# A change to a kernel

A Trainium2 kernel in raw Bass. Each change is traced through the code before it is run; then its result is given, and at the end why.

## The inputs

From the reference program:

~~~python
D_MODEL = 2048
BATCH = 1
SEQ = 256
DEPTH = 1
DN_HEADS = 8
DN_DK = 128
DN_DV = 128
CONV_W = 4
RET_HEADS = 8
RET_DK = 64
RET_DV = 128
CHUNK = 64
ROPE_BASE = 10000.0
N_KEYS = 128
N_EXPERTS = N_KEYS * N_KEYS
PK_HEADS = 8
PK_DQ = 256
PK_TOPK = 16
TOK_BLOCK = 128
PLE_DIM = 256
EPS = 1e-6
DN_QK = DN_HEADS * DN_DK
DN_V = DN_HEADS * DN_DV
CONV_CH = 2 * DN_QK + DN_V
RET_QK = RET_HEADS * RET_DK
RET_V = RET_HEADS * RET_DV
D_MIX = DN_V + RET_V
SPLIT_SIZES = (CONV_CH, DN_V, DN_HEADS, DN_HEADS, RET_QK, RET_QK, RET_V, RET_V)
IN_COLS = CONV_CH + DN_V + 2 * DN_HEADS + 2 * RET_QK + 2 * RET_V
kernel_name = "hybrid_deltanet_retention_peer_block"
_drawn_inputs = setup_inputs
def setup_inputs(seed: int = 0) -> dict:
    key = jax.random.key(seed)
    ks = jax.random.split(key, 24)
    f32 = jnp.float32
    def nrm(k, shape, scale):
        return jax.random.normal(k, shape, f32) * scale
    def gain(k, shape):
        return 1.0 + 0.02 * jax.random.normal(k, shape, f32)
    L = DEPTH
    x = nrm(ks[0], (BATCH, SEQ, D_MODEL), 1.0)
    p = nrm(ks[1], (L, BATCH, SEQ, PLE_DIM), 1.0)
    positions = (jax.random.randint(ks[2], (BATCH, 1), 0, 1024, dtype=jnp.int32)
                 + jnp.arange(SEQ, dtype=jnp.int32)[None, :])
    norm_mix = gain(ks[3], (L, D_MODEL))
    w_in = nrm(ks[4], (L, D_MODEL, IN_COLS), D_MODEL ** -0.5)
    conv_w = nrm(ks[5], (L, CONV_CH, CONV_W), CONV_W ** -0.5)
    a_log = jnp.log(jax.random.uniform(ks[6], (L, DN_HEADS), f32, 1.0, 16.0))
    dt = jnp.exp(jax.random.uniform(ks[7], (L, DN_HEADS), f32, math.log(1e-3), math.log(1e-1)))
    dt_bias = dt + jnp.log(-jnp.expm1(-dt))
    dn_norm = gain(ks[8], (L, DN_DV))
    ret_gn_w = gain(ks[9], (L, RET_V))
    ret_gn_b = nrm(ks[10], (L, RET_V), 0.02)
    w_out = nrm(ks[11], (L, D_MIX, D_MODEL), D_MIX ** -0.5)
    norm_ffn = gain(ks[12], (L, D_MODEL))
    w_pq = nrm(ks[13], (L, D_MODEL, PK_HEADS * PK_DQ), D_MODEL ** -0.5)
    sub_keys = nrm(ks[14], (L, PK_HEADS, 2, N_KEYS, PK_DQ // 2), (PK_DQ // 2) ** -0.5)
    expert_u = nrm(ks[15], (L, N_EXPERTS, D_MODEL), D_MODEL ** -0.5)
    expert_v = nrm(ks[16], (L, N_EXPERTS, D_MODEL), PK_HEADS ** -0.5)
    norm_ple = gain(ks[17], (L, D_MODEL))
    w_ple_gate = nrm(ks[18], (L, D_MODEL, D_MODEL), D_MODEL ** -0.5)
    w_ple_proj = nrm(ks[19], (L, PLE_DIM, D_MODEL), PLE_DIM ** -0.5)
    norm_final = gain(ks[20], (D_MODEL,))
    return {"x": x, "p": p, "positions": positions, "norm_mix": norm_mix, "w_in": w_in,
            "conv_w": conv_w, "a_log": a_log, "dt_bias": dt_bias, "dn_norm": dn_norm,
            "ret_gn_w": ret_gn_w, "ret_gn_b": ret_gn_b, "w_out": w_out, "norm_ffn": norm_ffn,
            "w_pq": w_pq, "sub_keys": sub_keys, "expert_u": expert_u, "expert_v": expert_v,
            "norm_ple": norm_ple, "w_ple_gate": w_ple_gate, "w_ple_proj": w_ple_proj,
            "norm_final": norm_final}
def setup_inputs(seed=0):
    import zlib
    import numpy as np
    out = dict(_drawn_inputs(seed))
    spreads = {}
    factors = {'dn_norm': 11.183,
     'ret_gn_w': 11.174,
     'ret_gn_b': 11.436,
     'norm_ffn': 7.489,
     'norm_ple': 64.0,
     'norm_final': 8.27}
    for name, (base, spread) in spreads.items():
        noise = np.random.default_rng([zlib.crc32(name.encode()), seed]).standard_normal(out[name].shape)
        drawn = base * np.exp(spread * noise) if base else spread * noise
        out[name] = __import__('jax').numpy.asarray(drawn.astype(out[name].dtype))
    for name, factor in factors.items():
        out[name] = (out[name] * factor).astype(out[name].dtype)
    return out
~~~

## The kernel

This version passes the check below. Parts that the changes do not touch are left out, as marked.

~~~python
from contextlib import ExitStack
import numpy as np
import concourse.bass as bass
from concourse import mybir
F32 = mybir.dt.float32
F32R = mybir.dt.float32r
BF16 = mybir.dt.bfloat16
I32 = mybir.dt.int32
U32 = mybir.dt.uint32
ALU = mybir.AluOpType
ACT = mybir.ActivationFunctionType
AX_X = mybir.AxisListType.X
ds = bass.ds
P = 128
SEQ = 256
TB = SEQ // P
D = 2048
DC = D // P
DN_HEADS, DK = 8, 128
RET_HEADS, RET_DK, RET_DV = 8, 64, 128
HALF = RET_DK // 2
CONV_CH = 3 * DN_HEADS * DK
# ... lines 23 to 28 left out
EPS = 1e-6
# ... lines 30 to 34 left out
GATE_TILES = 4
WEIGH_TILES = WEIGH_UNITS * UNIT_TILES + GATE_TILES
WEIGH_ROUNDS = WEIGH_TILES // 4
LAST_WEIGH = WEIGH_TILES * (WEIGHINGS - 1) + GATE_TILES
SPREAD = 512
G_CHUNKS = 4
G_BLOCKS = N_KEYS // G_CHUNKS
TWO_PI = 6.283185307179586
# ... lines 43 to 48 stand in the diff
U_BANK = 6
TILE = 1024
RAW = 4
SPLIT = 2
CONV_CHUNKS = CONV_CH // P
RQK_CHUNKS = 2 * RET_HEADS * RET_DK // P
IN_CHUNKS = CONV_CHUNKS + RQK_CHUNKS
ROW_GROUPS = 6
T_ROW = 2 * IN_CHUNKS
FEW = 32
# ... lines 59 to 64 left out
AB_ROUND = IN_CHUNKS // 2 - 2
T_OUT = T_ROW + 8 * ROW_GROUPS
# ... lines 67 to 74 left out
TAKEN_OUT = IN_CHUNKS + ROW_GROUPS + D // 512
# ... lines 76 to 78 left out
C_IDENT, C_IOTA, C_INVF = 0, 128, 256
# ... lines 80 to 82 left out
C_NEGA = C_LEVEL + LEVELS * P
C_NEGD = C_NEGA + P
C_RETD = C_NEGD + P
C_MIX = C_RETD + RET_HEADS * 3 * P
def shape_consts():
    i = np.arange(P)
    keep = np.zeros((P, C_KEEP), np.float32)
    keep[:, C_IDENT:C_IDENT + P] = np.eye(P)
# ... lines 91 to 96 left out
    for level in range(LEVELS):
# ... lines 98 to 109 left out
def build(nc, x, w_in_cols, w_in_rows, w_ab, w_out, w_pq, expert_u, u_table, v_table, w_gate, w_ple, p_t,
          positions, norm_ffn, keep_c, mix_c, norm_cols, conv_cols, sub_keys_t, ab_cols, dn_norm, ret_gn_w,
          ret_gn_b, norm_final, out, h_spill, gate_map, few_picks, few_scales):
    with ExitStack() as ctx:
        def sb(name, shape, dt=F32):
            return ctx.enter_context(nc.sbuf_tensor(name, shape, dt))
        def sem(name):
            return ctx.enter_context(nc.semaphore(name))
        arena = sb("arena", [P, CHUNKS * SEQ])
# ... lines 119 to 136 left out
        ps = ctx.enter_context(nc.psum_tensor("ps", [P, 8, 512], F32))
        ident = keep[:, C_IDENT:C_IDENT + P]
# ... lines 139 to 148 left out
        def region(start, *shape):
            n = int(np.prod(shape))
            v = arena[:, start:start + n]
            if len(shape) == 1:
                return v
            names = "abcd"[:len(shape)]
            return v.rearrange("p (" + " ".join(names) + ") -> p " + " ".join(names),
                               **dict(zip(names[1:], shape[1:])))
# ... lines 157 to 169 left out
        mixed = region(28672, TB, D)
# ... lines 171 to 195 left out
        def rest_tile(dve, n, slot, use, first=False):
# ... lines 197 to 199 left out
            dve.tensor_tensor(lo[:, use, :], raw[:, slot, :], hi[:, use, :].bitcast(F32),
                              ALU.subtract).then_inc(lo_ready, 1)
# ... lines 202 to 257 left out
        def dve_scale(dve, n, parts, summed):
# ... lines 259 to 264 left out
            dve.tensor_scalar(stat[:, 10:12], sums, 1.0 / D, EPS, ALU.mult, ALU.add).then_inc(mean_ready, 1)
# ... lines 266 to 280 left out
        def pe_turn_half(pe, rows_ap, half):
            for b in range(4):
                for k in range(4):
                    d, tb = 8 * half + 2 * b + k // 2, k % 2
                    mm = pe.transpose(ps[:, 4 - 4 * half + b, k * P:(k + 1) * P], rows_ap[:, tb, d * P:(d + 1) * P], ident)
                mm.then_inc(turned, 1)
        def pe_turn(pe, rows_ap, scaled=True):
            for b in range(8):
                for k in range(4):
                    d, tb = 2 * b + k // 2, k % 2
                    o, r = ps[:, b, k * P:(k + 1) * P], rows_ap[:, tb, d * P:(d + 1) * P]
                    if scaled:
                        mm = pe.matmul(o, r, diag[:, tb], start=True, stop=True)
                    else:
                        mm = pe.transpose(o, r, ident)
# ... lines 296 to 302 left out
        def dve_turn(dve, turn, w, half=None):
            for d in half_range(half):
                dve.wait_ge(act_hi_ready, DC * turn + 2 * (d // 2) + 2)
                src = turned_rows(d, half)
                dve.scalar_tensor_tensor(act_lo[:, d, :], src, 1.0 if w is None else ncol[:, w, d:d + 1],
                                         act_hi[:, d, :].bitcast(F32), ALU.mult, ALU.subtract).then_inc(act_lo_ready, 1)
# ... lines 309 to 311 left out
        taken, ab_copied, selector_ready = sem("taken"), sem("ab_copied"), sem("selector_ready")
# ... lines 313 to 316 left out
        ret_scores, ret_masked, ret_out = sem("ret_scores"), sem("ret_masked"), sem("ret_out")
        ret_copied, ret_centered, ret_squared = sem("ret_copied"), sem("ret_centered"), sem("ret_squared")
        ret_var, ret_root = sem("ret_var"), sem("ret_root")
        qk_squared, qk_summed, qk_root, qk_normed = (sem("qk_squared"), sem("qk_summed"), sem("qk_root"),
                                                     sem("qk_normed"))
        gate_in, gate_exp, gate_ln_in, gate_ln = sem("gate_in"), sem("gate_exp"), sem("gate_ln_in"), sem("gate_ln")
        decay_row, decay_col, decay_cols_ready = sem("decay_row"), sem("decay_col"), sem("decay_cols_ready")
        decay_exp = sem("decay_exp")
        decay_spread, expo_ready, decays_ready = sem("decay_spread"), sem("expo_ready"), sem("decays_ready")
        kv_turned, k_rows, v_rows = sem("kv_turned"), sem("k_rows"), sem("v_rows")
        kk_done, att_done, att_used = sem("kk_done"), sem("att_done"), sem("att_used")
        blocks_ready = sem("blocks_ready")
        inner_done, inner_copied, outer_done, inv_updated = (sem("inner_done"), sem("inner_copied"),
                                                             sem("outer_done"), sem("inv_updated"))
        rhs_ready, new_done, new_copied = sem("rhs_ready"), sem("new_done"), sem("new_copied")
        kd_ready, state_done, state_copied = sem("kd_ready"), sem("state_done"), sem("state_copied")
        from_state, q_state, q_state_copied = sem("from_state"), sem("q_state"), sem("q_state_copied")
# ... lines 334 to 345 stand in the diff
        blocks = region(6144, 4, 4, P)
        expo_a = region(6144, 4, 4, P)
        expo_d = region(14336, 4, 4, P)
        att = expo_d
        inner = region(25600, 4, 4, P)
        k_row = region(4096, 4, 4, P)
        v_row = [region(27648, 2, 4, P), region(13312, 2, 4, P)]
# ... lines 353 to 359 left out
        gcol = gate_t[:, 0:80].rearrange("p (b c) -> p b c", b=2)
# ... lines 361 to 365 left out
        ret_stat = gate_t[:, 176:176 + 64].rearrange("p (s b h) -> p s b h", s=4, b=2)
# ... lines 367 to 413 left out
        psg = ps[:].rearrange("p b (j n) -> p b j n", j=4)
# ... lines 415 to 419 left out
        level_mask = mixc[:, 0:LEVELS * P].rearrange("p (l n) -> p l n", l=LEVELS)
        ret_decay = mixc[:, C_RETD:].rearrange("p (h n) -> p h n", h=RET_HEADS)
        one_c, eps_c = one[:, 0:1], one[:, 1:2]
        trig_k, trig_p = region(6144, SEQ), region(6400, SEQ)
        def channel(what, g, j):
            b = g // 2
            return qkv[:, 8 * what + 4 * (g % 2) + j, b * P:(b + 1) * P]
# ... lines 427 to 447 left out
        def take_ple(dve, g):
            dve.wait_ge(lo_used, T_PLE + g + 1)
            dve.tensor_copy(ple[:, :, 512 * g:512 * (g + 1)],
                            ps[:, 2 - 2 * (g % 2):4 - 2 * (g % 2), :]).then_inc(taken, 1)
# ... lines 452 to 457 left out
        def _(sp):
# ... lines 459 to 473 left out
            sp.dma_start(gate_map.rearrange("(p a f) o -> p a (f o)", p=P, f=SPREAD),
                         zeros.unsqueeze(1).broadcast_to([P, CHUNKS * MANY // SPREAD, SPREAD])).then_inc(map_cleared, 16)
# ... lines 476 to 509 left out
        def _(act):
# ... lines 511 to 520 left out
            def silu_chunk(c, parity):
                hold(act, "act", convolved, c + 1)
                act.activation(qkv[:, ds(c, 1), :], conv_y[:, parity:parity + 1, :], ACT.Silu).then_inc(silu_done, 1)
# ... lines 524 to 533 left out
            with act.Fori(1, CONV_CHUNKS // 4) as i:
# ... lines 535 to 539 left out
            act.dma_start(mixed[:, 0, 0:1024], ret_gn_w.partition_broadcast(P)).then_inc(consts_landed, 16)
            act.dma_start(mixed[:, 1, 0:1024], ret_gn_b.partition_broadcast(P)).then_inc(consts_landed, 16)
            act.dma_start(pos_i, positions.partition_broadcast(P)).then_inc(consts_landed, 16)
            with act.Fori(CONV_CHUNKS // 4, CONV_CHUNKS // 2) as i:
# ... lines 544 to 547 left out
            with act.Fori(CONV_CHUNKS // 2 + 1, AB_ROUND + 1) as i:
# ... lines 549 to 551 left out
            with act.Fori(AB_ROUND + 1, IN_CHUNKS // 2) as i:
# ... lines 553 to 570 left out
            with act.Fori(0, 8) as p:
                for k in range(4):
                    round_tile(act, *tile_at(T_ROW + 16, p, 4, k))
                    if k == 0:
                        act.activation(squares, qkv2[:, ds(p, 1), :].rearrange("p a n -> p (a n)"),
                                       ACT.Square).then_inc(qk_squared, 1)
                    if k == 2:
                        act.wait_ge(qk_summed, p + 1)
                        act.activation(roots, ps[:, 5, :], ACT.Sqrt, bias=eps_c).then_inc(qk_root, 1)
            act.wait_ge(decay_cols_ready, 1)
# ... lines 581 to 588 stand in the diff
                    e = act.activation(expo_d[:, g, j], expo_d[:, g, j], ACT.Exp, bias=neg_g[:, g // 2, h:h + 1])
                e.then_inc(decays_ready, 1)
            act.wait_ge(taken, IN_CHUNKS + ROW_GROUPS)
            act.activation(rows[:, 0:2], rows[:, 0:2], ACT.Silu).then_inc(rows_silu, 1)
            act.activation(rows[:, 4:6], rows[:, 4:6], ACT.Silu).then_inc(rows_silu, 1)
            def k_to_rows(b):
                for g in range(2):
                    act.wait_ge(kv_turned, 4 * b + 2 * g + 1)
                    act.activation(k_row[:, 2 * b + g], psg[:, 2 * g], ACT.Copy).then_inc(k_rows, 1)
            k_to_rows(0)
            for tb in range(TB):
# ... lines 600 to 617 stand in the diff
                e = act.activation(k_dec[:, j // 4, j % 4], k_row[:, j // 4, j % 4], ACT.Copy, scale=end_dec[:, j:j + 1])
            e.then_inc(kd_ready, 1)
            for g in range(2):
                act.wait_ge(state_done, g + 1)
                act.activation(state[:, g], psg[:, 4 + g], ACT.Copy).then_inc(state_copied, 1)
            for g in range(2):
                act.wait_ge(q_state, g + 1)
                for j in range(4):
                    h = 4 * g + j
                    e = act.activation(q_out[:, g, j], psg[:, 2 + g, j], ACT.Copy, scale=exp_g[:, 1, h:h + 1])
# ... lines 628 to 645 left out
            def square_group(g, before):
                act.wait_ge(taken, before + g + 1)
# ... lines 648 to 662 left out
            def copy_scores(q):
                for tb in range(TB):
                    act.wait_ge(scores_done, TB * q + tb + 1)
                    act.activation(scores_quad[:, q, :, tb], ps[:, score_bank(q, tb), :].rearrange("p (j n) -> p j n", j=2),
# ... lines 667 to 674 left out
            def gelu_chunk(c, parity):
                hold(act, "act", pre_ready, c + 1)
                act.activation(experts[:, ds(c, 1), :], pre[:, parity:parity + 1, :], ACT.Gelu).then_inc(expert_bank, 1)
# ... lines 678 to 704 left out
            for g in range(FEW_GROUPS):
                at = slice(g * FEW, (g + 1) * FEW)
                expert_round(FEW_ROUND + g)
                act.dma_start(x_few[at], h_spill[MANY:SEQ, :]).then_inc(few_rows_in, 16)
                act.dma_start(few_stat[at], few_scales).then_inc(few_read, 16)
# ... lines 710 to 713 left out
            for g in range(FEW_GROUPS):
                at = slice(g * FEW, (g + 1) * FEW)
                picks = slice(g * FEW_STEPS, (g + 1) * FEW_STEPS)
                act.dma_start(few_pick[at], few_picks.rearrange("s q h r -> s q (h r)")[:, :, picks]).then_inc(few_read, 16)
# ... lines 718 to 768 left out
            for tb in range(TB):
                act.wait_ge(taken, TAKEN_H0 - TB + tb + 1)
                square(act, xh, tb, 0, 2)
            round_tile(act, *tile_at(T_PLE, 0, 4, 2))
            for tb in range(TB):
                act.wait_ge(taken, TAKEN_H - TB + tb + 1)
# ... lines 775 to 782 left out
            def sigmoid_group(g, parity):
                act.wait_ge(lo_used, T_GATE + 8 * g + 8)
                act.wait_ge(taken, TAKEN_PLE + g - 1)
# ... lines 786 to 798 left out
        def _(dve):
            dve.memset(ones_m, 1.0)
            dve.memset(one_c, 1.0)
            dve.memset(eps_c, EPS).then_inc(ones_ready, 1)
# ... lines 803 to 808 left out
            def convolve(c, parity):
# ... lines 810 to 813 left out
                dve.tensor_reduce(src, both_halves(parity), AX_X, ALU.add).then_inc(taken, 1)
# ... lines 815 to 821 left out
            def take_rqk(c, parity):
                dve.wait_ge(lo_used, 2 * c + 2)
                dve.tensor_reduce(rqk[:, ds(c - CONV_CHUNKS, 1), :], both_halves(parity).unsqueeze(1), AX_X,
                                  ALU.add).then_inc(taken, 1)
# ... lines 826 to 835 left out
            def ab_rest(half):
                dve.wait_ge(ab_hi_ready, half + 1)
                dve.tensor_tensor(ab_part(1), ab_w[:, 8 * half:8 * half + 8], ab_part(0).bitcast(F32),
                                  ALU.subtract).then_inc(ab_lo_ready, 1)
# ... lines 840 to 845 left out
            def take_rows(g, parity):
                dve.wait_ge(lo_used, T_ROW + 8 * g + 8)
                dve.tensor_scalar(rows[:, ds(g, 1)].rearrange("p a b c -> p (a b) c"),
                                  ps[:, 2 - 2 * parity:4 - 2 * parity, :], 1.0, None, ALU.mult).then_inc(taken, 1)
# ... lines 850 to 859 left out
            def gates_first():
                dve.tensor_copy(selector, ident[0:8, 0:8].unsqueeze(2).broadcast_to([8, 8, P])).then_inc(selector_ready, 1)
                dve.tensor_copy(tmp8[0:64, :], ps[0:64, 4, 0:SEQ]).then_inc(ab_copied, 1)
# ... lines 863 to 886 left out
            def rotate_q(x):
                dve.wait_ge(taken, IN_CHUNKS)
# ... lines 889 to 893 left out
            def normalise(p):
                dve.reciprocal(roots[:, SEQ:], roots[:, SEQ:])
                dve.drain()
                dve.scalar_tensor_tensor(qkv2[:, p], qkv2[:, p], DK ** -0.5 if p < 4 else 1.0, roots,
                                         ALU.mult, ALU.mult).then_inc(qk_normed, 1)
            group_round(T_ROW, 0, take_rows, first=True, between={
                1: lambda: take_rqk(IN_CHUNKS - 1, 1), 3: gates_first, 9: gates_second, 13: gates_third,
                11: lambda: rotate_q(0), 15: lambda: rotate_q(1)})
            for i in (1, 2):
                halves = {4 * u + 2: lambda p=4 * i - 4 + u: invert_roots(p) for u in range(4)}
                halves |= {4 * u + 3: lambda p=4 * i - 4 + u: normalise(p) for u in range(4)}
                group_round(T_ROW, i, take_rows, between=halves)
            take_rows(ROW_GROUPS - 1, 1)
            dve.wait_ge(decay_col, 1)
            dve.tensor_copy(gcol, ps[:, 3, 0:80].rearrange("p (b c) -> p b c", b=2)).then_inc(decay_cols_ready, 1)
            dve.drain()
            dve.tensor_scalar(neg_g, gcol[:, :, 0:8], -1.0, None, ALU.mult)
            dve.wait_ge(decay_spread, 1)
            dve.tensor_copy(g_end, spread[:, :, P - 1])
# ... lines 913 to 977 stand in the diff
                    if tb == 0:
                        dve.wait_ge(ret_root, 1)
                        dve.reciprocal(ret_stat[:, 3], ret_stat[:, 2])
                        dve.drain()
                    dve.tensor_tensor(r4[tb], r4[tb], over_head(3, tb), ALU.mult)
                elif step == 1:
                    dve.tensor_tensor(r, r, mixed[:, 0, 0:1024], ALU.mult)
                elif step == 2:
                    dve.tensor_tensor(r, r, mixed[:, 1, 0:1024], ALU.add)
# ... lines 987 to 991 left out
            def update_inverse(level, last=False, between={}):
                for g in range(4):
                    dve.wait_ge(outer_done, 4 * level + g - 3)
                    w = 1 << level
                    if not last:
                        x = halves_of(inv[:, g], level, 0)
                        dve.tensor_tensor(x, x, change(g).rearrange("p j (b w) -> p j b w", w=w), ALU.subtract)
                    if level <= SQUARE_LEVELS:
                        dve.drain()
                        turn_inverse(g)
                    else:
                        x = halves_of(inv_t[:, g], level, 1)
                        dve.tensor_tensor(x, x, change_t(g).rearrange("p j (b w) -> p j b w", w=w),
                                          ALU.subtract).then_inc(inv_updated, 1)
                    if not last:
# ... lines 1007 to 1013 stand in the diff
            update_inverse(5, between={0: lambda: ret_finish(0, 1), 1: lambda: ret_finish(1, 1),
                                       2: lambda: ret_finish(0, 2), 3: lambda: ret_finish(1, 2)})
            update_inverse(LEVELS - 1, last=True, between={0: lambda: ret_finish(0, 3), 1: lambda: ret_finish(1, 3)})
            for g in range(2):
                dve.wait_ge(new_done, g + 1)
                dve.tensor_copy(v_new[:, g], psg[:, g]).then_inc(new_copied, 1)
            for g in range(2):
                dve.wait_ge(o_done, g + 1)
                dve.tensor_copy(o_rows(g), psg[:, 6 + g]).then_inc(o_copied, 1)
            for g in range(2):
                dve.wait_ge(from_state, g + 1)
                for j in range(4):
                    h = 4 * g + j
                    e = dve.scalar_tensor_tensor(rhs[:, 2 + g, j], psg[:, g, j], neg_beta_exp[:, h:h + 1],
                                                 v_row[1][:, g, j], ALU.mult, ALU.add)
                e.then_inc(rhs_ready, 1)
            def o_mean_square(b):
# ... lines 1031 to 1034 left out
                dve.tensor_reduce(o_stat[:, 0, heads], o_sq[:, 2 * b:2 * b + 2].rearrange("p g j n -> p (g j) n"), AX_X,
                                  ALU.add)
                dve.drain()
                dve.tensor_scalar(o_stat[:, 1, heads], o_stat[:, 0, heads], 1.0 / DK, EPS, ALU.mult,
# ... lines 1039 to 1052 left out
            for g in range(2):
                dve.wait_ge(new_done, g + 3)
                dve.tensor_copy(v_new[:, 2 + g], psg[:, 4 + g]).then_inc(new_copied, 1)
            o_scale(0)
            for g in range(2):
                dve.wait_ge(q_state_copied, g + 1)
                dve.wait_ge(o_done, g + 3)
                dve.tensor_tensor(o_rows(2 + g), psg[:, g], q_out[:, g], ALU.add)
# ... lines 1061 to 1068 left out
            def take_out(g, parity):
                dve.wait_ge(lo_used, T_OUT + 8 * g + 8)
                dve.tensor_tensor(xh[:, :, ds(512 * g, 512)], ps[:, 2 - 2 * parity:4 - 2 * parity, :],
                                  xn[:, :, ds(512 * g, 512)], ALU.add).then_inc(taken, 1)
# ... lines 1073 to 1083 left out
            def take_query(c, parity):
                dve.wait_ge(lo_used, T_PQ + 2 * c + 2)
                dve.tensor_reduce(query_t[:, ds(c, 1), :], both_halves(parity).unsqueeze(1), AX_X, ALU.add).then_inc(taken, 1)
# ... lines 1087 to 1161 left out
            def weigh(w):
# ... lines 1163 to 1165 left out
                dve.tensor_tensor(gates3[:, units], best_all[:, units], top_first, ALU.subtract).then_inc(gates_in, 1)
# ... lines 1167 to 1250 left out
            def few_work(half, i, c):
                at = 16 * half * 8 + 4 * i + c
# ... lines 1253 to 1262 left out
            def stage_rest(v):
# ... lines 1264 to 1266 left out
                dve.tensor_tensor(stages[c][:, MANY:2 * MANY].unsqueeze(1), experts[:, ds(4 * r + c, 1), :],
                                  stages[c][:, 0:MANY].unsqueeze(1).bitcast(F32), ALU.subtract).then_inc(stage_lo_ready, 1)
# ... lines 1269 to 1297 left out
            def add_experts(half):
                for tb in range(TB):
                    dve.wait_ge(rows_done, TB * half + tb + 1)
                    dst = xh[:, tb, half * 1024:(half + 1) * 1024].rearrange("p (b n) -> p b n", b=2)
                    dve.tensor_tensor(dst, ps[:, 4 * half + 2 * tb:4 * half + 2 * tb + 2, :], dst,
                                      ALU.add).then_inc(taken, 1)
# ... lines 1304 to 1307 left out
            dve.tensor_tensor(act_lo[:, 8:10, :], p_rows, act_hi[:, 8:10, :].bitcast(F32),
                              ALU.subtract).then_inc(p_lo_ready, 1)
# ... lines 1310 to 1331 left out
            def add_ple(g):
                dve.drain()
                dst = xh[:, :, 512 * g:512 * (g + 1)]
                dve.tensor_tensor(dst, dst, gate_sig[:, g % 2], ALU.add).then_inc(taken, 1)
# ... lines 1336 to 1351 left out
        def _(pool):
# ... lines 1353 to 1380 left out
            pool.wait_ge(taken, IN_CHUNKS)
# ... lines 1382 to 1386 left out
            pool.tensor_tensor(z, z, dn_w.unsqueeze(1).broadcast_to([P, 16, P]), ALU.mult).then_inc(z_weighted, 1)
# ... lines 1388 to 1416 left out
            for g in range(3):
                pool.wait_ge(taken, TAKEN_PLE + g + 1)
# ... lines 1419 to 1422 left out
        def _(pe):
# ... lines 1424 to 1427 left out
            def pair_chunk(base, i, c, turn=None, bank=0, between=None, tokens=SEQ):
                for k in range(2):
                    n, _, use, _ = tile_at(base, i, 4, 2 * c + k)
                    pair_tile(pe, n, use, k, ps[:, bank + c, :], turn=turn, tokens=tokens)
                    if between and k == 0:
                        between()
            pair_chunk(0, 0, 0, turn=0)
            pair_chunk(0, 0, 1)
            def ab_products(half):
                pe.wait_ge(ab_hi_ready, half + 1)
                pe.wait_ge(ab_lo_ready, half + 1)
                for d8 in range(8):
                    d, o = 8 * half + d8, ps[0:64, 4, 0:SEQ]
# ... lines 1441 to 1444 left out
            for start, stop in ((1, AB_ROUND), (AB_ROUND, IN_CHUNKS // 2)):
                with pe.Fori(start, stop) as i:
                    for c in range(2):
                        pe.wait_ge(taken, 2 * i + c - 1)
# ... lines 1449 to 1452 left out
            def row_groups(base, count, taken_before, turn=None, between=None, bank=0):
                def row_round(i, turn):
                    for g in range(2):
                        pe.wait_ge(taken, taken_before - 1 + 2 * i + g)
                        for k in range(8):
                            n, _, use, _ = tile_at(base, i, 16, 8 * g + k)
                            row_tile(pe, n, use, k, [ps[:, bank + 2 - 2 * g + tb, :] for tb in range(TB)],
                                     turn=turn if g == 0 else None)
                            if between:
                                between(i, 8 * g + k)
                row_round(0, turn)
                with pe.Fori(1, count // 2) as i:
                    row_round(i, None)
            def sum_squares(i, k):
                if not (isinstance(i, int) and i == 0) and k % 4 == 1:
                    p = 4 * i - 4 + k // 4
                    pe.wait_ge(qk_squared, p + 1)
                    pe.matmul(ps[:, 5, :], ones_m, squares, start=True, stop=True).then_inc(qk_summed, 1)
            row_groups(T_ROW, ROW_GROUPS, IN_CHUNKS, between=sum_squares)
            pe.wait_ge(decay_row, 1)
            pe.wait_ge(taken, IN_CHUNKS + ROW_GROUPS - 1)
            for b in range(TB):
                mm = pe.transpose(ps[:, 3, 40 * b:40 * b + 40], gb[0:40, b * P:(b + 1) * P], ident[0:40, 0:40])
            mm.then_inc(decay_col, 1)
            pe.wait_ge(selector_ready, 1)
            pe.wait_ge(ab_copied, 1)
            pe.wait_ge(qk_root, 8)
# ... lines 1480 to 1497 stand in the diff
                for g in range(2):
                    for kv in range(2):
# ... lines 1500 to 1539 stand in the diff
                        if level < LEVELS - 1:
                            mm = pe.matmul(change(g)[:, j], inner[:, g, j], half_of(inv[:, g, j], level, 0), start=True, stop=True)
                    for j in range(4):
                        if level > SQUARE_LEVELS:
                            mm = pe.matmul(change_t(g)[:, j], inv[:, g, j], half_of(inner[:, g, j], level, 1),
                                           start=True, stop=True)
                    mm.then_inc(outer_done, 1)
                inner_products(0)
# ... lines 1548 to 1554 left out
            pe.wait_ge(inv_updated, 4 * LEVELS)
            for g in range(2):
                for j in range(4):
                    mm = pe.matmul(psg[:, g, j], inv_t[:, g, j], v_row[0][:, g, j], start=True, stop=True)
                mm.then_inc(new_done, 1)
            pe.wait_ge(kd_ready, 1)
            for g in range(2):
                pe.wait_ge(new_copied, g + 1)
                for j in range(4):
                    mm = pe.matmul(psg[:, 4 + g, j], k_dec[:, g, j], v_new[:, g, j], start=True, stop=True)
                mm.then_inc(state_done, 1)
            for g in range(2):
                for j in range(4):
                    mm = pe.matmul(psg[:, 6 + g, j], att[:, g, j], v_new[:, g, j], start=True, stop=True)
                mm.then_inc(o_done, 1)
            for g in range(2):
                pe.wait_ge(state_copied, g + 1)
                for j in range(4):
                    mm = pe.matmul(psg[:, g, j], channel(1, 2 + g, j), state[:, g, j], start=True, stop=True)
                mm.then_inc(from_state, 1)
            for g in range(2):
                for j in range(4):
                    mm = pe.matmul(psg[:, 2 + g, j], channel(0, 2 + g, j), state[:, g, j], start=True, stop=True)
                mm.then_inc(q_state, 1)
            for g in range(2):
                pe.wait_ge(rhs_ready, g + 1)
                for j in range(4):
                    mm = pe.matmul(psg[:, 4 + g, j], inv_t[:, 2 + g, j], rhs[:, 2 + g, j], start=True, stop=True)
                mm.then_inc(new_done, 1)
            for g in range(2):
                pe.wait_ge(new_copied, g + 3)
                for j in range(4):
                    mm = pe.matmul(psg[:, g, j], att[:, 2 + g, j], v_new[:, 2 + g, j], start=True, stop=True)
# ... lines 1588 to 1595 left out
            def score_keys(q):
                pe.wait_ge(taken, TAKEN_OUT + 4 * q + 4)
# ... lines 1598 to 1606 left out
            for i in range(1, PQ_CHUNKS // 2):
                for c in range(2):
                    pe.wait_ge(taken, TAKEN_OUT - 1 + 2 * i + c)
# ... lines 1610 to 1612 left out
            def expert_round(i):
                for c in range(2):
                    if not (isinstance(i, int) and i == 0):
                        pe.wait_ge(pre_ready, 2 * i + c - 1)
                    pair_chunk(T_U, i, c, bank=U_BANK, tokens=MANY,
                               between=(lambda: score_keys(3)) if isinstance(i, int) and c == 0 else None)
# ... lines 1619 to 1655 left out
            def ple_tile(g):
                n, _, use, _ = tile_at(T_PLE, 0, 4, g)
                pe.wait_ge(taken, TAKEN_H0 if g < 2 else TAKEN_H + g - 1)
# ... lines 1659 to 1668 left out
            pe.wait_ge(taken, TAKEN_H)
# ... lines 1670 to 1672 left out
            pe.wait_ge(taken, TAKEN_PLE)
# ... lines 1674 to 1676 left out
def kernel(**inputs):
# ... lines 1678 to 1691 left out
    at = _np.cumsum([0, CONV_CH, 1024, 8, 8, 512, 512, 1024, 1024])
# ... lines 1693 to 1737 left out
~~~

## The check

Each version is built for the chip and then run in the instruction-level simulator with its race detector on. The run must end, and the outputs must be finite and agree with the reference within bounds. A version can fail by a data race, a semaphore race, a deadlock, NaN or inf, wrong values, a read of memory that it has not written, or a refusal by the build. The simulator fills memory that was never written with NaN and refuses most reads of bytes that still belong to an earlier tile.

## Change 1, to the kernel above

~~~diff
--- before.py
+++ after.py
@@ -43,6 +43,7 @@
 TWO_PI_PARTS = (6.28125, 0.001934051513671875, 1.2556659146142806e-06)
 PI_BELOW = 3.1415925
 ROUNDER = 12582912.0
+HEAD_ORDER = (0, 2, 1, 3)
 LEVELS = 7
 SECOND_ORDER = ((0, 4, 4), (4, 8, -4), (8, G_BLOCKS, 0))
 SQUARE_LEVELS = 4
@@ -334,12 +335,13 @@
         o_done, o_copied, o_mean, o_root = sem("o_done"), sem("o_copied"), sem("o_mean"), sem("o_root")
         z_weighted = sem("z_weighted")
         x_again, h_ready, h_spilled = sem("x_again"), sem("h_ready"), sem("h_spilled")
-        att_ret = region(0, RET_HEADS, 3 * P)
+        att_first = mixed[:, 0, 1024:2048].rearrange("p (h t) -> p h t", h=RET_HEADS)
+        att_second = [mixed[:, 1, 1024:2048].rearrange("p (h t) -> p h t", h=4), region(22528, 4, 2 * P)]
         sin_t, cos_t = region(3072, SEQ), region(3328, SEQ)
         angle, turns = region(3584, SEQ), region(3840, SEQ)
         rot = region(4096, 4, 2, SEQ)
         rot_tmp = region(6144, 4, 2, SEQ)
-        ret_sq = region(25600, TB, 1024)
+        ret_sq = [region(22528, 1024), region(12288, 1024)]
         a_mat = region(0, 4, 4, P)
         inv = region(2048, 4, 4, P)
         inv_t = region(18432, 4, 4, P)
@@ -581,8 +583,8 @@
             act.activation(exp_g, gcol[:, :, 0:8], ACT.Exp).then_inc(decay_exp, 1)
             act.wait_ge(decay_cols_ready, 2)
             act.activation(end_dec, end_dec, ACT.Exp).then_inc(decay_exp, 1)
-            for g in range(4):
-                act.wait_ge(expo_ready, 2 * g + 2)
+            for n, g in enumerate(HEAD_ORDER):
+                act.wait_ge(expo_ready, 2 * n + 2)
                 for j in range(4):
                     h = 4 * (g % 2) + j
                     act.activation(expo_a[:, g, j], expo_a[:, g, j], ACT.Exp, bias=gcol[:, g // 2, h:h + 1])
@@ -600,18 +602,21 @@
                 act.wait_ge(ret_out, tb + 1)
                 act.activation(mixed[:, tb, 1024:2048], ps2[:, 2 + tb], ACT.Copy).then_inc(ret_copied, 1)
             k_to_rows(1)
-            for tb in range(TB):
+            def square_ret(tb):
                 act.wait_ge(ret_centered, tb + 1)
-                act.activation(ret_sq[:, tb], mixed[:, tb, 1024:2048], ACT.Square).then_inc(ret_squared, 1)
+                act.activation(ret_sq[tb], mixed[:, tb, 1024:2048], ACT.Square).then_inc(ret_squared, 1)
+            square_ret(0)
             def copy_inner(level):
                 for g in range(4):
                     act.wait_ge(inner_done, 4 * level + g - 3)
                     act.activation(inner[:, g], psg[:, g], ACT.Copy).then_inc(inner_copied, 1)
-            act.wait_ge(ret_var, 1)
             copy_inner(1)
+            act.wait_ge(kv_turned, 8)
+            square_ret(1)
+            copy_inner(2)
             act.wait_ge(ret_var, 1)
             act.activation(ret_stat[:, 2], ret_stat[:, 1], ACT.Sqrt).then_inc(ret_root, 1)
-            with act.Fori(2, LEVELS) as level:
+            with act.Fori(3, LEVELS) as level:
                 copy_inner(level)
             act.wait_ge(inv_updated, 4 * LEVELS)
             for j in range(8):
@@ -913,65 +918,84 @@
             dve.drain()
             dve.tensor_tensor(end_dec, g_end, gcol[:, 0, 0:8], ALU.subtract).then_inc(decay_cols_ready, 1)
             dve.wait_ge(k_rotated, 2)
-            for g in range(4):
+            for g in HEAD_ORDER:
                 src = spread[:, 4 * (g % 2):4 * (g % 2) + 4, (g // 2) * P:(g // 2 + 1) * P]
                 dve.scalar_tensor_tensor(expo_a[:, g], src, -1.0, neg_a.broadcast_to([P, 4, P]), ALU.mult,
                                          ALU.add).then_inc(expo_ready, 1)
                 dve.tensor_tensor(expo_d[:, g], src, neg_d.broadcast_to([P, 4, P]), ALU.add).then_inc(expo_ready, 1)
-            for h in range(RET_HEADS):
+            def mask_blocks(level, g):
+                mask = level_mask[:, level:level + 1] if isinstance(level, int) else level_mask[:, ds(level, 1)]
+                dve.tensor_tensor(blocks[:, g], a_mat[:, g], mask.broadcast_to([P, 4, P]), ALU.mult).then_inc(blocks_ready, 1)
+            def mask_scores(h):
                 dve.wait_ge(ret_scores, h + 1)
-                dve.tensor_tensor(att_ret[:, h], ps[:, h, 0:3 * P], ret_decay[:, h], ALU.mult).then_inc(ret_masked, 1)
+                dve.tensor_tensor(att_first[:, h], ps[:, 4 + h % 4, 0:P], ret_decay[:, h, 0:P], ALU.mult)
+                dve.tensor_tensor(att_second[h // 4][:, h % 4], ps[:, 4 + h % 4, P:3 * P], ret_decay[:, h, P:3 * P],
+                                  ALU.mult).then_inc(ret_masked, 1)
+            def take_kk(n):
+                g = HEAD_ORDER[n]
+                dve.wait_ge(decays_ready, n + 1)
+                dve.wait_ge(kk_done, n + 1)
+                for j in range(4):
+                    h = 4 * (g % 2) + j
+                    dve.scalar_tensor_tensor(a_mat[:, g, j], psg[:, g, j], gcol[:, g // 2, 32 + h:33 + h],
+                                             expo_a[:, g, j], ALU.mult, ALU.mult)
+                dve.drain()
+                mask_blocks(0, g)
             def v_to_rows(b):
                 dve.drain()
                 for g in range(2):
                     dve.wait_ge(kv_turned, 4 * b + 2 * g + 2)
                     beta = gcol[:, b, 32 + 4 * g:36 + 4 * g].unsqueeze(2).broadcast_to([P, 4, P])
                     dve.tensor_tensor(v_row[b][:, g], psg[:, 2 * g + 1], beta, ALU.mult).then_inc(v_rows, 1)
+            eye = ident.unsqueeze(1).broadcast_to([P, 4, P])
+            def first_inverse(g):
+                dve.tensor_tensor(inv[:, g], eye, blocks[:, g], ALU.subtract)
+                dve.drain()
+                mask_blocks(1, g)
+            def turn_inverse(g):
+                dve.transpose(inv_t[:, g].rearrange("p j n -> p (j n)"),
+                              inv[:, g].rearrange("p j n -> p (j n)")).then_inc(inv_updated, 1)
+            for h in range(4):
+                mask_scores(h)
+                take_kk(h)
+            mask_scores(4)
+            first_inverse(0)
+            mask_scores(5)
+            first_inverse(1)
+            mask_scores(6)
+            mask_scores(7)
             v_to_rows(0)
+            first_inverse(2)
+            first_inverse(3)
             dve.wait_ge(decay_exp, 1)
             dve.scalar_tensor_tensor(neg_beta_exp, exp_g[:, 1], -1.0, gcol[:, 1, 32:40], ALU.mult, ALU.mult)
             r4 = [mixed[:, tb, 1024:2048].rearrange("p (h d) -> p h d", h=RET_HEADS) for tb in range(TB)]
-            s4 = [ret_sq[:, tb].rearrange("p (h d) -> p h d", h=RET_HEADS) for tb in range(TB)]
+            s4 = [ret_sq[tb].rearrange("p (h d) -> p h d", h=RET_HEADS) for tb in range(TB)]
             def over_head(s, tb):
                 return ret_stat[:, s, tb].unsqueeze(2).broadcast_to([P, RET_HEADS, RET_DV])
-            for tb in range(TB):
+            def centre_ret(tb):
                 dve.wait_ge(ret_copied, tb + 1)
                 dve.tensor_reduce(ret_stat[:, 0, tb], r4[tb], AX_X, ALU.add)
                 dve.drain()
                 dve.tensor_scalar(ret_stat[:, 0, tb], ret_stat[:, 0, tb], 1.0 / RET_DV, None, ALU.mult)
                 dve.drain()
                 dve.tensor_tensor(r4[tb], r4[tb], over_head(0, tb), ALU.subtract).then_inc(ret_centered, 1)
-            dve.wait_ge(kv_turned, 8)
-            v_to_rows(1)
-            for tb in range(TB):
+            def sum_ret_squares(tb):
                 dve.wait_ge(ret_squared, tb + 1)
                 dve.tensor_reduce(ret_stat[:, 1, tb], s4[tb], AX_X, ALU.add)
-            dve.drain()
-            dve.tensor_scalar(ret_stat[:, 1], ret_stat[:, 1], 1.0 / RET_DV, EPS, ALU.mult, ALU.add).then_inc(ret_var, 1)
-            dve.wait_ge(decays_ready, 4)
-            def mask_blocks(level, g):
-                mask = level_mask[:, level:level + 1] if isinstance(level, int) else level_mask[:, ds(level, 1)]
-                dve.tensor_tensor(blocks[:, g], a_mat[:, g], mask.broadcast_to([P, 4, P]), ALU.mult).then_inc(blocks_ready, 1)
+            def ret_variance():
+                sum_ret_squares(1)
+                dve.drain()
+                dve.tensor_scalar(ret_stat[:, 1], ret_stat[:, 1], 1.0 / RET_DV, EPS, ALU.mult, ALU.add).then_inc(ret_var, 1)
+            centre_ret(0)
+            dve.wait_ge(ret_out, 2)
             for g in range(4):
-                dve.wait_ge(kk_done, g + 1)
-                for j in range(4):
-                    h = 4 * (g % 2) + j
-                    e = dve.scalar_tensor_tensor(a_mat[:, g, j], psg[:, g, j], gcol[:, g // 2, 32 + h:33 + h],
-                                                 expo_a[:, g, j], ALU.mult, ALU.mult)
-                dve.drain()
-                mask_blocks(0, g)
+                turn_inverse(g)
+            v_to_rows(1)
             for g in range(4):
                 dve.wait_ge(att_done, g + 1)
                 dve.tensor_tensor(att[:, g], psg[:, 4 + g], expo_d[:, g], ALU.mult).then_inc(att_used, 1)
-            def turn_inverse(g):
-                dve.transpose(inv_t[:, g].rearrange("p j n -> p (j n)"),
-                              inv[:, g].rearrange("p j n -> p (j n)")).then_inc(inv_updated, 1)
-            eye = ident.unsqueeze(1).broadcast_to([P, 4, P])
-            for g in range(4):
-                dve.tensor_tensor(inv[:, g], eye, blocks[:, g], ALU.subtract)
-                dve.drain()
-                turn_inverse(g)
-                mask_blocks(1, g)
+            centre_ret(1)
             def ret_finish(tb, step):
                 r = mixed[:, tb, 1024:2048]
                 if step == 0:
@@ -1007,7 +1031,7 @@
                         mask_blocks(level + 1, g)
                     if g in between:
                         between[g]()
-            update_inverse(1)
+            update_inverse(1, between={0: lambda: sum_ret_squares(0), 3: ret_variance})
             update_inverse(2)
             update_inverse(3)
             update_inverse(4, between={1: lambda: ret_finish(0, 0), 3: lambda: ret_finish(1, 0)})
@@ -1480,18 +1504,26 @@
             for h in range(DN_HEADS):
                 mm = pe.matmul(spread[:, h, :], selector[:, h, :], gb[0:8, :], start=True, stop=True)
             mm.then_inc(decay_spread, 1)
+            pe.wait_ge(taken, IN_CHUNKS + ROW_GROUPS)
+            pe.wait_ge(qk_normed, 8)
+            pe.wait_ge(decay_cols_ready, 1)
+            for g in HEAD_ORDER:
+                for j in range(4):
+                    mm = pe.matmul(psg[:, g, j], channel(1, g, j), channel(1, g, j), start=True, stop=True)
+                mm.then_inc(kk_done, 1)
             pe.wait_ge(q_rotated, 2)
             pe.wait_ge(k_rotated, 2)
-            pe.wait_ge(taken, IN_CHUNKS + ROW_GROUPS)
             for h in range(RET_HEADS):
-                if h == 3:
-                    pe.wait_ge(decay_cols_ready, 1)
-                if h == 4:
+                if h == 0:
+                    pe.wait_ge(expo_ready, 4)
+                if h == 2:
                     pe.wait_ge(expo_ready, 8)
+                if h >= 4:
+                    pe.wait_ge(ret_masked, h - 3)
                 g, rowsl = h // 4, slice(HALF * (h % 4), HALF * (h % 4 + 1))
                 for m, (c0, c1), at in ((0, (0, SEQ), 0), (1, (P, SEQ), SEQ)):
                     for x12 in range(2):
-                        mm = pe.matmul(ps[:, h, at:at + c1 - c0], rot[rowsl, 2 + x12, g, m * P:(m + 1) * P],
+                        mm = pe.matmul(ps[:, 4 + h % 4, at:at + c1 - c0], rot[rowsl, 2 + x12, g, m * P:(m + 1) * P],
                                        rot[rowsl, x12, g, c0:c1], start=(x12 == 0), stop=(x12 == 1))
                 mm.then_inc(ret_scores, 1)
             def turn_kv(b):
@@ -1500,40 +1532,39 @@
                         for j in range(4):
                             mm = pe.transpose(psg[:, 2 * g + kv, j], channel(1 + kv, 2 * b + g, j), ident)
                         mm.then_inc(kv_turned, 1)
-            pe.wait_ge(qk_normed, 8)
-            pe.wait_ge(ret_masked, 4)
+            pe.wait_ge(blocks_ready, 4)
             turn_kv(0)
             pe.wait_ge(ret_masked, 8)
             for tb in range(TB):
                 for h in range(RET_HEADS):
                     o = ps[:, 4 + 2 * tb + h // 4, (h % 4) * P:(h % 4 + 1) * P]
                     for m in range(tb + 1):
-                        mm = pe.matmul(o, att_ret[:, h, (tb + m) * P:(tb + m + 1) * P],
+                        weights = att_second[h // 4][:, h % 4, m * P:(m + 1) * P] if tb else att_first[:, h]
+                        mm = pe.matmul(o, weights,
                                        rows[:, 2 + h // 4, m, (h % 4) * P:(h % 4 + 1) * P],
                                        start=(m == 0), stop=(m == tb))
                 mm.then_inc(ret_out, 1)
             pe.wait_ge(k_rows, 2)
             pe.wait_ge(v_rows, 2)
             turn_kv(1)
-            pe.wait_ge(k_rows, 4)
-            pe.wait_ge(v_rows, 4)
-            for g in range(4):
-                for j in range(4):
-                    mm = pe.matmul(psg[:, g, j], channel(1, g, j), channel(1, g, j), start=True, stop=True)
-                mm.then_inc(kk_done, 1)
             pe.wait_ge(ret_copied, 2)
             for g in range(4):
                 for j in range(4):
                     mm = pe.matmul(psg[:, 4 + g, j], channel(1, g, j), channel(0, g, j), start=True, stop=True)
                 mm.then_inc(att_done, 1)
-            pe.wait_ge(att_used, 4)
+            pe.wait_ge(k_rows, 4)
+            pe.wait_ge(v_rows, 4)
             for level in range(1, LEVELS):
                 def inner_products(g, level=level):
+                    if level == 1:
+                        pe.wait_ge(inv_updated, g + 1)
                     pe.wait_ge(blocks_ready, 4 * level + g + 1)
                     for j in range(4):
                         mm = pe.matmul(psg[:, g, j], blocks[:, g, j], inv_t[:, g, j], start=True, stop=True)
                     mm.then_inc(inner_done, 1)
                 def outer_products(g, level=level):
+                    if level == 1:
+                        pe.wait_ge(att_used, 4)
                     pe.wait_ge(inner_copied, 4 * level + g - 3)
                     pe.wait_ge(inv_updated, 4 * level + g - 3)
                     for j in range(4):
~~~

### Trace

1. Hunks in order.
   - `HEAD_ORDER = (0, 2, 1, 3)` is new.
   - `att_ret` becomes `att_first` (mixed[0], columns 1024:2048) and `att_second` (mixed[1], columns 1024:2048, and arena 22528..23552). `ret_sq` moves to 22528..23552 and 12288..13312.
   - ACT takes the decay exponentials in the new order. It splits the squares, adds `kv_turned` 8, and peels level 2.
   - DVE interleaves score masking with the kk products and forms the inverse early. It moves the transposes behind `ret_out` 2, moves `v_to_rows(1)`, and delays the variance.
   - PE issues kk first in banks 0-3 and scores in banks 4-7. It adds waits on `blocks_ready` 4, `inv_updated` and `att_used`.

2. Do the kk products overwrite live PSUM? They write banks 0-3. PE waits `taken` IN_CHUNKS + ROW_GROUPS, `qk_normed` 8 and `decay_cols_ready` 1. These cover the row results, the normalised keys, and the gcol copy out of bank 3. Closed by those three waits.

3. Scores against `spread`. The source has eight heads of 256 fp32, two per bank. Groups 0 and 2 read heads 0-3, and groups 1 and 3 read heads 4-7. At h=0 PE waits `expo_ready` 4, so the first two groups are finished. At h=2 it waits 8. From the conditions on h this frees the first two banks and then the last two, if `spread` starts at bank 4; its definition is left out. At h=4 bank 4 is reused after `ret_masked` 1; at h=7 bank 7 is reused after 4. Each mask increments after its second read, so the count covers both instructions by queue order and completion on DVE.

4. Does the interleaving deadlock? DVE masks 0, takes kk 0, and so on through 3, then masks 4 to 7. PE score 4 needs mask 0, and score 7 needs mask 3. ACT counts with n, so `decays_ready` n+1 belongs to HEAD_ORDER[n], the group that `take_kk(n)` uses. `kk_done` follows the same order. No cycle here.

5. The first inverse. `blocks` shares 6144..8192 with `expo_a`, but group g of `expo_a` is consumed before `dve.drain()` and `mask_blocks(0, g)`. `blocks_ready` reaches 4 only after all four level-0 masks, since level-1 masks begin in `first_inverse(0)`. PE's wait for 4 therefore frees banks 0-3 for `turn_kv(0)`. `inv` at 2048..4096 covers the old sine and cosine. Scores already waited `q_rotated` 2 and `k_rotated` 2, and DVE waited for scores before writing it.

6. Retention reuse. ACT copy tb=0 overwrites `att_first` after `ret_out` 1, while tb=1 products read only `att_second`. Copy tb=1 waits `ret_out` 2. `ret_sq[0]` over `att_second[1]` is written later on ACT, behind that wait. `ret_sq[1]` at 12288 is guarded by the new `act.wait_ge(kv_turned, 8)`. That guard only makes sense if the v channels lie at 12288.

7. Layout of those channels, from printed facts. `qkv` has 24 chunks of 256, that is 6144 elements. Q and K channels stay live through `q_state`. The arena is used by `a_mat` 0..2048, `inv` ..4096, `k_row` ..6144, `blocks` ..8192, then `expo_d` from 14336. The space 8192..14336 is exactly 6144. This puts v chunks 16-23 at 12288..14336 and chunks 20-23 at 13312..14336, the range of `v_row[1]`. The `qkv` definition is left out, so this is an inference. The removed wait and the new ACT wait both fit it.

8. Which waits leave with the moved block? The old code had `dve.wait_ge(kv_turned, 8)` directly before `v_to_rows(1)`. The new code has `dve.wait_ge(ret_out, 2)`, four `turn_inverse` calls, then `v_to_rows(1)`. Inside, g=0 waits `4 * b + 2 * g + 2` = 6, and g=1 waits 8.

9. PE order in `turn_kv(1)`: g=0 k gives 5, g=0 v gives 6, g=1 k gives 7, g=1 v gives 8. The g=1 v transposes read `channel(2, 3, j)`: chunks 20+j, columns 128:256. Chunk 20's part is 13440..13568, chunk 21's is 13696..13824. At count 6 DVE may write `v_row[1][:, 0]`, all of 13312..13824. PE may not yet have read either part.

10. Does another wait order them? `ret_out` 2 precedes `turn_kv(1)` on PE and says nothing of its end. `v_to_rows(1)` starts with a drain, which concerns DVE alone. The `k_rows` waits are PE's and the `kv_turned` 8 wait is ACT's. The four DVE transposes may in practice take longer than PE's turn, but PE also waits for `k_rows` 2 and `v_rows` 2, and elapsed time is not a dependency. The Trainium skill's architecture page says engines run in parallel and synchronise only through semaphores. No printed line orders this write after that read.

11. Remaining places. `inv_t` at 18432 is written after `ret_out` 2, a fitting guard for the rows operands. Level-1 inner products wait `inv_updated` g+1, `blocks_ready` g+5 and the v/k row counts. Outer products wait `att_used` 4 before writing the upper banks. `ret_variance` needs `ret_squared` 2, which ACT gives after `copy_inner(1)`; PE reaches inner level 1 without it. Level 2 inner copies precede the square root, and `ret_finish` needs that root only at level 4. No cycle is found.

12. Weighing. The counts, banks and other aliases close. The removed `kv_turned` 8 leaves DVE's write of `v_row[1][:, 0]` unordered with PE's last v transposes over the inferred `qkv` bytes. The race detector is expected to report it before any value comparison. The residual doubt is the unseen `qkv` address.

Verdict before the run: it fails with a data race (chance of passing: 10 in 100).

### Result

The version failed with a data race.

~~~text
RaceCondition: Single-core race (core 0)
WRITE(arena) without proper synchronization with prior op READ(arena) which is PE instruction #1799, but this WRITE is only synchronized with PE instructions through #1794.
Prior Instruction I-10765 :  PE Matmult out=[dt.float32@ps_set+1536:[[4096, 128], [1, 128]]] in=[dt.float32@keep_set:[[259, 128], [1, 128]], dt.float32@arena_set+13440:[[32768, 128], [1, 128]]] start_tensor_calc=True stop_tensor_calc=True is_transpose=True tile_size=(128, 128) tile_position=(0, 0) 
Current Instruction I-3986 : DVE TensorTensor wait:S[kv_turned]>=6 out=[dt.float32@arena_set+13312:[[32768, 128], [1, 512]]] in=[dt.float32@ps_set+512:[[4096, 128], [1, 512]], dt.float32@gate_in_sb_set+584:[[2048, 128], [1, 4], [0, 128]]] op=AluOpType.mult  update:S[v_rows]++1
~~~

## Trying a fix

Steps 8 to 10 found this: the TensorTensor waiting `kv_turned` 6 writes `arena` 13312..13824, while PE instruction #1799 still reads 13440, beyond the synchronised #1794. The repair must restore `dve.wait_ge(kv_turned, 8)` directly before `v_to_rows(1)`, covering both v groups.

~~~diff
--- before.py
+++ after.py
@@ -992,4 +992,5 @@
             for g in range(4):
                 turn_inverse(g)
+            dve.wait_ge(kv_turned, 8)
             v_to_rows(1)
             for g in range(4):
~~~

Count 8 comes from PE's last v transpose, so both writes of `v_row[1]` follow every read in `turn_kv(1)`. PE needs only `k_rows` 2 and `v_rows` 2 to get there, and both come earlier, so the wait adds no cycle. `ret_sq[1]` already has its own wait. The remaining risk is a second race hidden by the first, likely at an address whose definition is left out, such as `att_second[1]` or `mixed`. Chance of passing: 85 in 100.

The patched version passed the check.

The run confirms that waiting for `kv_turned` 8 ends the race with no deadlock or wrong value; the patched version was not run on a chip. It cures the fault and keeps the change, giving up only the overlap of DVE's first scaling with PE's last transposes. "must restore … directly before `v_to_rows(1)`" is too strict: any DVE position after `v_to_rows(0)`, whose `v_rows` 2 PE awaits before `turn_kv(1)`, and ahead of the first `v_row[1]` write would do. The try counts `att_second[1]` and `mixed` among the addresses whose definitions are left out, but both definitions are printed.

## Why change 1 failed

The Trainium skill's architecture page gives the rule: engines synchronise only through semaphores. Before the change `dve.wait_ge(kv_turned, 8)` protected the write. The eighth increment sits on the last v transpose, and the skill's TensorE page says that matmuls complete in program order. A chip is exposed too: if DVE wins, the transposes of chunks 20 and 21 can read scaled rows instead of v. How often it would win was not measured.

The trace in hindsight. The verdict was right, and steps 8 to 10 decided it. Step 1 lists `att_used` among the waits that PE adds, but that wait for 4 is moved: it stood before the level loop and now stands in `outer_products` at level 1.

Step 3 rested on the unprinted start of `spread`, and step 7 inferred the `qkv` address. The message settles the address where it matters: its read starts where step 9 put chunk 20's part. The remark in step 10 that four DVE transposes may outlast PE's turn was rightly given no weight. The patched version keeps the other aliases and bank reuse that the trace closed, and the simulator accepts them.

To carry over. When a block that writes memory which another engine reads is moved, list the waits that stood before it as well as those inside it. For each write, check that the semaphore waits ahead of it, directly or through a chain, cover the last earlier read of those bytes on every other engine.
